# A change to a kernel

A Trainium2 kernel in raw Bass for eight cores. Each change is traced through the code before it is run; then its result is given, and at the end why.

## The inputs

From the reference program:

~~~python
D_MODEL = 1024
BATCH = 16
SEQ = 256
DEPTH = 1
DEC_BATCH = 8
DEC_SEQ = 1024
PAST_LEN = 512
GRID_W = 64
MIX_W = D_MODEL
RET_W = MIX_W // 2
RET_HEADS = 4
RET_HEAD_DIM = RET_W // RET_HEADS
SSD_W = MIX_W - RET_W
SSD_HEAD_DIM = 64
SSD_HEADS = SSD_W // SSD_HEAD_DIM
SSD_GROUPS = 2
SSD_STATE = 128
HEADS_PER_GROUP = SSD_HEADS // SSD_GROUPS
CONV_W = 5
CONV_CH = SSD_W + 2 * SSD_GROUPS * SSD_STATE
CHUNK = 64
D_FF = -(-8 * D_MODEL // (3 * 256)) * 256
ROPE_BASE = 10000.0
EPS = 1e-6
ALPHA = (2.0 * DEPTH) ** 0.25
BETA = (8.0 * DEPTH) ** -0.25
IN_SPLITS = (RET_W, 2 * RET_W, 3 * RET_W, 4 * RET_W, 4 * RET_W + SSD_W, 4 * RET_W + SSD_W + CONV_CH)
IN_COLS = 4 * RET_W + SSD_W + CONV_CH + SSD_HEADS
kernel_name = "hymba_retention_ssd_prefix_flow_step"
def setup_inputs(seed: int = 0) -> dict:
    key = jax.random.key(seed)
    ks = jax.random.split(key, 32)
    f32 = jnp.float32
    nrm = lambda k, shape, s: jax.random.normal(k, shape, f32) * s
    gamma0 = 1.0 - 2.0 ** (-5.0 - np.arange(RET_HEADS))
    logit0 = jnp.asarray(np.log(gamma0 / (1.0 - gamma0)), f32)
    dt_f = jnp.exp(jax.random.uniform(ks[12], (DEPTH, SSD_HEADS), f32, np.log(1e-3), np.log(1e-1)))
    dt_b = jnp.exp(jax.random.uniform(ks[13], (DEPTH, SSD_HEADS), f32, np.log(1e-3), np.log(1e-1)))
    inv_sp = lambda d: d + jnp.log(-jnp.expm1(-d))
    return {
        'x_prompt': nrm(ks[0], (BATCH, SEQ, D_MODEL), 1.0),
        'x_sample': nrm(ks[1], (DEC_BATCH, DEC_SEQ, D_MODEL), 1.0),
        'state_ret': nrm(ks[2], (DEC_BATCH, DEPTH, 2, RET_HEADS, RET_HEAD_DIM, RET_HEAD_DIM), 0.1),
        'state_ssd': nrm(ks[3], (DEC_BATCH, DEPTH, 2, SSD_HEADS, SSD_STATE, SSD_HEAD_DIM), 0.1),
        'c': nrm(ks[4], (DEC_BATCH, D_MODEL), 1.0),
        'c_ctx': nrm(ks[5], (D_MODEL,), 0.5),
        'w_in': nrm(ks[6], (DEPTH, D_MODEL, IN_COLS), D_MODEL ** -0.5),
        'ret_decay_fwd': logit0[None, :] + nrm(ks[7], (DEPTH, RET_HEADS), 0.05),
        'ret_decay_bwd': logit0[None, :] + nrm(ks[8], (DEPTH, RET_HEADS), 0.05),
        'conv_w': nrm(ks[9], (DEPTH, CONV_W, CONV_CH), CONV_W ** -0.5),
        'conv_b': nrm(ks[10], (DEPTH, CONV_CH), 0.02),
        'dt_bias_fwd': inv_sp(dt_f),
        'dt_bias_bwd': inv_sp(dt_b),
        'a_log_fwd': jnp.log(jax.random.uniform(ks[14], (DEPTH, SSD_HEADS), f32, 1.0, 16.0)),
        'a_log_bwd': jnp.log(jax.random.uniform(ks[15], (DEPTH, SSD_HEADS), f32, 1.0, 16.0)),
        'd_skip': 1.0 + nrm(ks[16], (DEPTH, SSD_HEADS), 0.1),
        'ssd_norm_w': 1.0 + nrm(ks[17], (DEPTH, SSD_W), 0.1),
        'w_out': nrm(ks[18], (DEPTH, MIX_W, D_MODEL), BETA * MIX_W ** -0.5),
        'ln1_g': 1.0 + nrm(ks[19], (DEPTH, D_MODEL), 0.05),
        'ln1_b': nrm(ks[20], (DEPTH, D_MODEL), 0.02),
        'w_gate': nrm(ks[21], (DEPTH, D_MODEL, D_FF), D_MODEL ** -0.5),
        'w_up': nrm(ks[22], (DEPTH, D_MODEL, D_FF), D_MODEL ** -0.5),
        'w_down': nrm(ks[23], (DEPTH, D_FF, D_MODEL), BETA * D_FF ** -0.5),
        'ln2_g': 1.0 + nrm(ks[24], (DEPTH, D_MODEL), 0.05),
        'ln2_b': nrm(ks[25], (DEPTH, D_MODEL), 0.02),
        'w_ada': nrm(ks[26], (DEPTH, D_MODEL, 6 * D_MODEL), 0.5 * D_MODEL ** -0.5),
        'b_ada': nrm(ks[27], (DEPTH, 6 * D_MODEL), 0.02),
    }
~~~

## The kernel

This version passes the check below. Parts that the changes do not touch are left out, as marked.

~~~python
import contextlib
import heapq
import math
import numpy as np
import concourse.bass as bass
import concourse.mybir as mybir
from concourse.bass_utils import run_bass_kernel_spmd
F32 = mybir.dt.float32
BF16 = mybir.dt.bfloat16
U8 = mybir.dt.uint8
AF = mybir.ActivationFunctionType
ALU = mybir.AluOpType
SZ = {F32: 4, BF16: 2}
PE, ACT, DVE, POOL, SP = "tensor", "scalar", "vector", "gpsimd", "sync"
ENGS = [PE, ACT, DVE, POOL, SP]
D = 1024
NT = 1536
NTT = 12
INC = 3592
DFF = 2816
EPS = 1e-6
ALPHA = 2.0 ** 0.25
NEG = -32768.0
SEQS = [(0, 8), (8, 2), (10, 2)]
LSC = -0.5 * math.log(128.0)
CONST_BYTES = 5120
TABLE = {AF.Silu: "S", AF.Exp: "E", AF.Ln: "E"}
class Op:
    __slots__ = ("idx", "eng", "fn", "is_dma", "dsem", "dval", "deps", "inc", "cval", "cost", "fin", "npend", "succ", "start",
                 "aps", "table", "prio", "nbytes", "out")
    def __init__(self, idx, eng, fn, is_dma):
        self.idx, self.eng, self.fn, self.is_dma = idx, eng, fn, is_dma
        self.dsem, self.dval, self.deps, self.inc, self.cval = None, 0, [], False, 0
        self.cost, self.fin, self.npend, self.succ = 0.3, 0.0, 0, []
        self.start, self.aps, self.table, self.prio, self.nbytes, self.out = 0.0, None, None, 0.0, 0, False
class Prog:
    def __init__(self, nc):
        self.nc = nc
        self.ops = []
        self.last_w = {}
        self.readers = {}
        self.dma_sems = {}
        self.out_dma_ops = []
        self.last_dma = {}
        self.cellcache = {}
        self.prio = 0.0
# ... lines 47 to 116 left out
    def op(self, eng, fn, reads, writes, cost, table=None):
        o = Op(len(self.ops), eng, fn, False)
        o.cost, o.table, o.prio = cost, table, self.prio
        self.ops.append(o)
        self._record(o, reads, writes)
        return o
    def dma(self, eng, fn, semkey, reads, writes, nbytes, is_output=False, after=()):
        o = Op(len(self.ops), eng, fn, True)
        o.nbytes, o.prio = nbytes, self.prio
        o.cost = 2.5 + nbytes / 290e3
        ent = self.dma_sems.setdefault(semkey, [None, 0])
        ent[1] += 16
        o.dsem, o.dval = semkey, ent[1]
        self.ops.append(o)
        self._record(o, reads, writes)
        extra = list(after)
        prev = self.last_dma.get(semkey)
        if prev is not None:
            extra.append(prev)
        for p in extra:
            if p not in o.deps:
                o.deps.append(p)
        o.deps.sort(key=lambda q: q.idx)
        self.last_dma[semkey] = o
        if is_output:
            self.out_dma_ops.append(o)
        return o
    def schedule(self):
# ... lines 145 to 151 left out
        def lat(d, o):
            if d.is_dma:
                return 0.1
            if d.eng == PE:
                return 0.0 if o.eng == PE and not o.is_dma else 0.35
            if d.eng == o.eng:
                return 0.1
            return 0.22
# ... lines 160 to 175 left out
        def push(o):
            rt = 0.0
            for d in o.deps:
                rt = max(rt, d.fin + lat(d, o))
            ready[o.idx] = rt
            heapq.heappush(pend[o.eng], (rt, o.idx, o))
# ... lines 182 to 185 left out
        while done < n:
# ... lines 187 to 225 left out
            if o.is_dma:
                tcur[e] = st + (0.9 if e == POOL else 0.08)
                s0 = max(tcur[e] + 0.6, pipe[0])
                pipe[0] = s0 + o.nbytes / 290e3
# ... lines 230 to 241 left out
    def emit(self, stack):
# ... lines 243 to 245 left out
        esem = {e: stack.enter_context(nc.semaphore("c_" + e)) for e in ENGS}
        for i, (k, ent) in enumerate(self.dma_sems.items()):
            ent[0] = stack.enter_context(nc.semaphore("d%d" % i))
# ... lines 249 to 251 left out
        def skip(d, o):
            return (not d.is_dma) and d.eng == PE and o.eng == PE and not o.is_dma
# ... lines 254 to 258 left out
        for e in ENGS:
            seenpos = {}
            for o in order[e]:
# ... lines 262 to 269 left out
                for pe_, m in last.items():
                    if seenpos.get(pe_, -1) >= pos[m.idx]:
                        continue
                    seenpos[pe_] = pos[m.idx]
                    m.inc = True
                    lst.append(m)
                need[o.idx] = lst
# ... lines 277 to 282 left out
        seen = {e: {} for e in ENGS}
# ... lines 284 to 302 left out
            def body(eng):
                for o, wl in per_eng[engname]:
                    for sem, val in wl:
                        eng.wait_ge(sem, val)
                    ins = o.fn(eng)
                    if o.is_dma:
                        ins.then_inc(dma_sems[o.dsem][0], 16)
                    elif o.inc:
                        ins.then_inc(esem[engname], 1)
                if engname == SP:
                    for k, v in final_waits.items():
                        eng.wait_ge(dma_sems[k][0], v)
# ... lines 315 to 317 left out
        block.vector(make(DVE))
        block.gpsimd(make(POOL))
        block.sync(make(SP))
TABWAIT = 6.0
CF_IDENT, CF_UTRI, CF_ONES, CF_DELTA, CF_POSF, CF_POSB, CF_TAIL, CF_MSK, CF_COS, CF_SIN = 0, 128, 256, 384, 512, 640, 768, 772, 1060, 2084
CF_N = 3108
CB_IDENT, CB_ONES, CB_N = 0, 128, 256
# ... lines 325 to 355 left out
def build():
    nc = bass.Bass("TRN2", target_bir_lowering=False)
    P = Prog(nc)
    di = lambda name, shape: nc.dram_tensor(name, list(shape), F32, kind="ExternalInput").ap()
    do = lambda name, shape: nc.dram_tensor(name, list(shape), F32, kind="ExternalOutput").ap()
# ... lines 361 to 376 left out
    gscr_d = nc.dram_tensor("gscr", [4, 1024], F32, kind="Internal").ap()
    st = contextlib.ExitStack()
    ARENA = 212800
    arena = nc.alloc_sbuf_tensor("arena", [128, ARENA], U8)
    psum = nc.alloc_psum_tensor("psum", [128, 4096], F32)
    K = 1024
    def V(off, n, dt):
        off = int(off)
        assert off % 4 == 0 and off + n * SZ[dt] <= ARENA, (off, n)
        return arena[:, off:off + n * SZ[dt]].bitcast(dt)
    def PS(b, n=512, off=0):
        return psum[:, b * 512 + off:b * 512 + off + n]
    def fs(ap):
        n = 1
        for d in ap.shape[1:]:
            n *= int(d)
        return n
    def inps(ap):
        return ap.tensor.name == "psum"
    def isap(v):
        return v is not None and not isinstance(v, (int, float))
    def mm(out, lhsT, rhs, start, stop):
        n_ = fs(rhs)
        c = max(0.027, 0.004 + n_ * 0.000414) * (4.0 if rhs.dtype == F32 else 1.0)
        return P.op(PE, lambda e: e.matmul(out, lhsT=lhsT, rhs=rhs, start=start, stop=stop), [lhsT, rhs], [out], c)
    def act(out, in_, func, bias=None, scale=None, accum_out=None):
        kw = {}
        n_ = fs(in_)
        c = (0.164 if inps(in_) else 0.2) + n_ * 0.00084
        if bias is not None:
            kw["bias"] = bias
        if scale is not None:
            kw["scale"] = scale
            c += 0.1 if isap(scale) else 0.0
        if accum_out is not None:
            kw["accum_out"] = accum_out
            c += 0.19
        return P.op(ACT, lambda e: e.activation(out=out, in_=in_, func=func, **kw),
                    [in_] + [v_ for v_ in (bias, scale) if isap(v_)], [out] + ([accum_out] if accum_out is not None else []),
                    c, TABLE.get(func))
    def vcost(eng, out, ins):
        n_ = fs(out)
        if eng == POOL:
            return 0.07 + n_ * 0.00225
        if n_ <= 16:
            return 0.12
        if any(inps(a) for a in ins):
            return 0.15 + n_ * 0.00105
        if all(a.dtype == BF16 for a in list(ins) + [out]):
            return 0.1 + n_ * 0.00085
        return 0.1 + n_ * (0.0015 if len(ins) > 1 else 0.00105)
    def veng(eng):
        return {DVE: DVE, POOL: POOL}[eng]
    def tt(out, in0, in1, op, eng=DVE):
        return P.op(veng(eng), lambda e: e.tensor_tensor(out=out, in0=in0, in1=in1, op=op), [in0, in1], [out],
                    vcost(eng, out, [in0, in1]))
    def ts(out, in0, s1, op0, s2=None, op1=None, eng=DVE):
        if op1 is None:
            return P.op(veng(eng), lambda e: e.tensor_scalar(out=out, in0=in0, scalar1=s1, scalar2=None, op0=op0),
                        [in0] + [v_ for v_ in (s1,) if isap(v_)], [out], vcost(eng, out, [in0]))
        return P.op(veng(eng), lambda e: e.tensor_scalar(out=out, in0=in0, scalar1=s1, scalar2=s2, op0=op0, op1=op1),
                    [in0] + [v_ for v_ in (s1, s2) if isap(v_)], [out], vcost(eng, out, [in0]))
    def stt(out, in0, scalar, in1, op0, op1, accum_out=None):
        kw = {} if accum_out is None else {"accum_out": accum_out}
        return P.op(DVE, lambda e: e.scalar_tensor_tensor(out=out, in0=in0, scalar=scalar, in1=in1, op0=op0, op1=op1, **kw),
                    [in0, in1] + [v_ for v_ in (scalar,) if isap(v_)], [out] + ([] if accum_out is None else [accum_out]),
                    vcost(DVE, out, [in0, in1]))
    def cp(out, in_, eng=DVE):
        return P.op(veng(eng), lambda e: e.tensor_copy(out=out, in_=in_), [in_], [out], vcost(eng, out, [in_]))
    def memset(ap, val, eng=DVE):
        return P.op(veng(eng), lambda e: e.memset(ap, val), [], [ap], vcost(eng, ap, []) * 0.5)
    def recip(out, in_):
        return P.op(DVE, lambda e: e.reciprocal(out=out, in_=in_), [in_], [out], vcost(DVE, out, [in_]))
    def dma(eng, out, in_, key, is_output=False, after=()):
        nb = int(out.shape[0]) * fs(out) * 4
        return P.dma(eng, lambda e: e.dma_start(out=out, in_=in_), key, [in_], [out], nb, is_output, after)
    def bcast_row(off, n):
        return rows_d[0:1, off:off + n].partition_broadcast(128).rearrange("p a n -> p (a n)")
    def tr(out, in_):
        return P.op(PE, lambda e: e.transpose(out=out, in_=in_, identity=ident_f), [in_, ident_f], [out], 0.13)
    SLOT = 8320
# ... lines 458 to 464 left out
    def small(n, dt=F32):
        a = V(m[0], n, dt)
        m[0] += (n * SZ[dt] + 3) // 4 * 4
        assert m[0] <= 5 * K, m[0]
        return a
# ... lines 470 to 503 left out
    BT = V(80 * K, 2 * NT, BF16).rearrange("p (g t) -> p g t", g=2)
    CT = V(86 * K, 2 * NT, BF16).rearrange("p (g t) -> p g t", g=2)
# ... lines 506 to 518 left out
    def ring_load(parts, after=()):
        s = ring_n[0] % 4
        ring_n[0] += 1
        base = o_ring + s * SLOT
        for ip, (src, off_elems, nk, ncol) in enumerate(parts):
            dst = V(base + off_elems * 2, nk * ncol, BF16).rearrange("p (k n) -> p k n", k=nk)
            dma(POOL, dst, src, "ring%d_%d" % (s, ip), after=after)
        return base
    def w_slot(src, c0, ncol=512, after=()):
        base = ring_load([(src[:, c0:c0 + ncol].rearrange("(k p) n -> p k n", p=128), 0, 8, ncol)], after)
        return V(base, 8 * ncol, BF16).rearrange("p (k n) -> p k n", k=8)
    bk = [0]
    bset = [[0, 1, 2, 3]]
    def nb():
        b = bset[0][bk[0] % len(bset[0])]
        bk[0] += 1
        return b
    pk_ = [0]
    def npair(pairs):
        b = pairs[pk_[0] % len(pairs)]
        pk_[0] += 1
        return b
# ... lines 541 to 549 left out
    def x_load(ck, half, after=()):
        t0 = ck * 4 + half * 2
        dst = V(62 * K + t0 * 4 * K, 2048, F32).rearrange("p (j f) -> p j f", j=2)
        return dma(SP, dst, x_d[t0 * 128:(t0 + 2) * 128, :].rearrange("(j p) f -> p j f", p=128), "x%d_%d" % (ck, half), after=after)
    P.prio = 1.5e5
    x_load(0, 0)
# ... lines 556 to 558 left out
    def mod_slot(wv, ft0):
        b = nb()
        for j in range(4):
            for kt in range(8):
                mm(PS(b, 2, j * 2), wv[:, kt, j * 128:(j + 1) * 128], scv3[:, kt, :], kt == 0, kt == 7)
        tt(modT[:, ft0 * 2:(ft0 + 4) * 2].rearrange("p (f c) -> p f c", c=2),
           PS(b, 8).rearrange("p (f c) -> p f c", c=2),
           cols[:, C_BADA + ft0:C_BADA + ft0 + 4].unsqueeze(2).to_broadcast([128, 4, 2]), ALU.add)
    def mod_load(ft0):
        return w_slot(w_ada_d, ft0 * 128)
    wx1 = V(110 * K, 8 * 520, BF16).rearrange("p (k n) -> p k n", k=8)
    def modulate(dst, src, scale, bias):
        nonlocal nn
        if nn % 2 == 0:
            act(dst, src, AF.Identity, bias=bias, scale=scale)
        else:
            ts(dst, src, scale, ALU.mult, s2=bias, op1=ALU.add)
        nn += 1
    def x_transposed(ck, dst):
        nonlocal nn
        for kt in range(8):
            b = nb()
            for j in range(4):
                tr(PS(b, 128, j * 128), xst[ck * 4 + j][:, kt * 128:(kt + 1) * 128])
            if nn % 2 == 0:
                act(dst[:, kt, :], PS(b), AF.Copy)
            else:
                cp(dst[:, kt, :], PS(b))
            nn += 1
    nn = 0
# ... lines 589 to 593 left out
    P.prio = 5e4
    dma(POOL, wBC, w_in_d[:, 3072:3592].rearrange("(k p) n -> p k n", p=128), "wBC")
    bc_op = P.ops[-1]
    dma(POOL, V(1536, 256, BF16), cb_d[:, 0:256], "c1")
    P.prio = 0.0
    xl = [x_load(ck, half, after=[bc_op]) for ck in (1, 2) for half in range(2)]
# ... lines 600 to 612 left out
    def hT_chunk(ck):
        nonlocal nn
        cond = 0 if ck < 2 else 1
        tsl = slice(ck * 512, (ck + 1) * 512)
        if ck > 0:
            x_transposed(ck, xTf[:, :, tsl])
        for kt in range(8):
            if nn % 2 == 0:
                act(hT[:, kt, tsl], xTf[:, kt, tsl], AF.Copy, scale=sc1p3[:, kt, cond:cond + 1])
            else:
                ts(hT[:, kt, tsl], xTf[:, kt, tsl], sc1p3[:, kt, cond:cond + 1], ALU.mult)
            nn += 1
    def shift_h():
# ... lines 626 to 629 left out
        s4 = shb[:].rearrange("p (k s c) -> p k s c", s=2, c=2)
        cp(s4[:, :, 0, :], sh1)
        tt(s4[:, :, 1, :], sh1, s4[:, :, 0, :], ALU.subtract)
        for j in range(4):
            for kt in range(8):
                mm(PS(6, 4, j * 4), wBC[:, kt, j * 128:(j + 1) * 128], shb[:, kt * 4:(kt + 1) * 4], kt == 0, kt == 7)
        p4 = PS(6, 16).rearrange("p (j s c) -> p j s c", j=4, s=2)
        nb3 = nbias[:].rearrange("p (j c) -> p j c", c=2)
        cp(nb3, p4[:, :, 0, :])
        tt(nb3, nb3, p4[:, :, 1, :], ALU.add)
        ts(nbias[:], nbias[:], -1.0, ALU.mult)
# ... lines 641 to 662 left out
    def ret_tables():
        dma(SP, tpos, cf_d[:, CF_DELTA:CF_DELTA + 384], "tpos", after=[xs_op])
        for h in range(4):
            hs = slice(h * 128, (h + 1) * 128)
            ts(e1[:, hs], tpos[:, 0:128], lg[:, h:h + 1], ALU.mult)
            ts(e2[:, hs], tpos[:, 0:128], nlg[:, 4 + h:5 + h], ALU.mult)
        tt(e1, e1, e2, ALU.min)
        act(Dmask, e1, AF.Exp, bias=lscb[:, 0:1])
        for d, dst in ((0, rowF), (1, rowB)):
            for h in range(4):
                act(dst[:, h * 128:(h + 1) * 128], tpos[:, 128 + d * 128:256 + d * 128], AF.Exp, scale=lg[:, d * 4 + h:d * 4 + h + 1])
    def fm_proj(wv, j, ck, b):
        for kt in range(8):
            mm(PS(b), wv[:, kt, j * 128:(j + 1) * 128], hT[:, kt, ck * 512:(ck + 1) * 512], kt == 0, kt == 7)
    def tm_proj(wv, t, b):
        for kt in range(8):
            mm(PS(b), hT[:, kt, t * 128:(t + 1) * 128], wv[:, kt, 0:512], kt == 0, kt == 7)
    XW = 1548
    XOFF = [2, 1030, 1290]
    diagw = V(180 * K, 4 * 5 * 128, BF16).rearrange("p (c j m) -> p c j m", c=4, j=5)
    xbcR = [V(110 * K + 8 * 520 * 2 + i * 3100, XW, BF16) for i in range(4)]
    xsT = [V(186 * K + i * 3 * K, NT, BF16) for i in range(2)]
    def tok2xcol(ck):
        if ck < 2:
            return [(0, 512, XOFF[0] + ck * 512)]
        return [(0, 256, XOFF[1]), (256, 256, XOFF[2])]
    ncv = [0]
    ntb = [0]
    nev = [0]
    def taps(ct):
        for jj in range(5):
            sc_ = cols[:, C_CONVW + ct * 5 + jj:C_CONVW + ct * 5 + jj + 1]
            ts(diagw[:, ct % 4, jj, :], ident_f[:], sc_, ALU.mult, eng=DVE if jj % 2 == 0 else POOL)
    def xbc_proj(wv, j, ct, ck):
        b = nb()
        fm_proj(wv, j, ck, b)
        for (o, n, xc) in tok2xcol(ck):
            if nev[0] % 2 == 0:
                cp(xbcR[ct % 4][:, xc:xc + n], PS(b, n, o))
            else:
                act(xbcR[ct % 4][:, xc:xc + n], PS(b, n, o), AF.Copy)
        nev[0] += 1
    def conv(ct, bias):
        xb = xbcR[ct % 4]
        if ct < 4:
            dst = xsT[ct % 2]
        elif ct < 6:
            dst = BT[:, ct - 4, :]
        else:
            dst = CT[:, ct - 6, :]
        for ck in range(3):
            b = 4 + ncv[0] % 2
            ncv[0] += 1
            for (o, n, xc) in tok2xcol(ck):
                for jj in range(5):
                    mm(PS(b, n, o), diagw[:, ct % 4, jj, :], xb[:, xc + jj - 2:xc + jj - 2 + n], jj == 0, jj == 4)
            act(dst[:, ck * 512:(ck + 1) * 512], PS(b), AF.Silu, bias=bias[0 if ck < 2 else 1])
        if ct < 6:
            for ck in range(3):
                b = 6 + ntb[0] % 2
                ntb[0] += 1
                for j4 in range(4):
                    t = ck * 4 + j4
                    mm(PS(b, 128, j4 * 128), dst[:, t * 128:(t + 1) * 128], ident_b[:], True, True)
                src = PS(b).rearrange("p (t c) -> p t c", t=4)
                if ct < 4:
                    cp(xs_tm[:, ck * 4:ck * 4 + 4, ct * 128:(ct + 1) * 128], src)
                else:
                    act(B_tm[:, ck * 4:ck * 4 + 4, (ct - 4) * 128:(ct - 3) * 128], src, AF.Copy)
    convb = lambda ct: [cols[:, C_CONVB + ct:C_CONVB + ct + 1]] * 2
    def zero_pads(r):
        for (c0_, c1_) in ((0, 2), (1026, 1030), (1286, 1290), (1546, 1548)):
            memset(xbcR[r][:, c0_:c1_], 0.0, eng=POOL)
    for ct in (4, 5, 6, 7):
        taps(ct)
    for ck in range(3):
        hT_chunk(ck)
        for ct in (4, 5, 6, 7):
            xbc_proj(wBC, ct - 4, ct, ck)
    wxs = w_slot(w_in_d, 2560, after=[xl[3]])
    xs_op = P.ops[-1]
    shift_h()
    for t in range(NTT):
        for kt in range(8):
            mm(PS(7, 8, t * 8), hT[:, kt, t * 128:(t + 1) * 128], wBC[:, kt, 512:520], kt == 0, kt == 7)
    cp(dtraw[:], PS(7, 96))
    cwsum = small(4)
    cbias = small(8)
    P.op(DVE, lambda e: e.tensor_reduce(out=cwsum[:], in_=cols[:, C_CONVW + 20:C_CONVW + 40].rearrange("p (c j) -> p c j", j=5),
                                        axis=mybir.AxisListType.X, op=ALU.add), [cols[:, C_CONVW + 20:C_CONVW + 40]], [cwsum[:]], 0.15)
    cb3 = cbias[:].rearrange("p (j c) -> p j c", c=2)
    tt(cb3, nbias[:].rearrange("p (j c) -> p j c", c=2), cwsum[:].unsqueeze(2).to_broadcast([128, 4, 2]), ALU.mult)
    tt(cb3, cols[:, C_CONVB + 4:C_CONVB + 8].unsqueeze(2).to_broadcast([128, 4, 2]), cb3, ALU.subtract)
    for ct in (4, 5, 6, 7):
        for c, c0_, c1_ in ((0, 0, 2), (0, 1026, 1028), (1, 1028, 1030), (1, 1286, 1290), (1, 1546, 1548)):
            cp(xbcR[ct % 4][:, c0_:c1_], nbias[:, (ct - 4) * 2 + c:(ct - 4) * 2 + c + 1].to_broadcast([128, c1_ - c0_]))
        conv(ct, [cbias[:, (ct - 4) * 2 + c:(ct - 4) * 2 + c + 1] for c in range(2)])
    for ct in range(4):
        taps(ct)
        zero_pads(ct)
        for ck in range(3):
            xbc_proj(wxs, ct, ct, ck)
        conv(ct, convb(ct))
    wm24 = w_slot(w_ada_d, 3072, after=[xs_op])
    wz = w_slot(w_in_d, 2048, after=[xs_op])
    wm28 = w_slot(w_ada_d, 3584, after=[xs_op])
    pool_off = [152 * K]
    def pl(n, dt=F32):
        a = V(pool_off[0], n, dt)
        pool_off[0] += n * SZ[dt]
        return a.rearrange("p (b d) -> p b d", b=NTT)
    cstS = V(136 * K, 5120, BF16)
    EXPO = V(146 * K, 576, F32).rearrange("p (b d) -> p b d", b=NTT)
    rsT = V(146 * K + 2304, NT, BF16)
    X, AX, DT, LA, LNDT, CUM, TOT, UU, LL = [pl(192) for _ in range(9)]
    RSRC = pl(384)
    EXPIN = pl(576)
    SPL3 = pl(1152)
    R1 = pl(384)
    H1B = pl(384, BF16)
    assert pool_off[0] <= 177 * K
    dtr3 = dtraw[:].rearrange("p (b h) -> p b h", b=NTT)
    X4 = X.rearrange("p b (d h) -> p b d h", d=2)
    tt(X4, dtr3.unsqueeze(2).to_broadcast([128, NTT, 2, 8]),
       smalls[:, 0:16].rearrange("p (d h) -> p d h", d=2).unsqueeze(1).to_broadcast([128, NTT, 2, 8]), ALU.add)
    act(AX, X, AF.Abs)
    act(AX, AX, AF.Exp, scale=-1.0)
    ts(UU, AX, 1.0, ALU.add)
    act(LL, UU, AF.Ln)
    ts(UU, UU, -1.0, ALU.add, s2=1e-30, op1=ALU.max)
    recip(UU, UU)
    tt(LL, LL, UU, ALU.mult)
    tt(AX, AX, LL, ALU.mult)
    ts(X, X, 0.0, ALU.max)
    tt(DT, X, AX, ALU.add)
    ts(DT, DT, 1e-30, ALU.max)
    tt(LA, DT, nA[:].unsqueeze(1).to_broadcast([128, NTT, 16]), ALU.mult)
    act(LNDT, DT, AF.Ln)
    for b in range(NTT):
        mm(PS(7, 16, b * 16), utri_f[:], LA[:, b, :], True, True)
        mm(PS(7, 16, 192 + b * 16), ones_f[:], LA[:, b, :], True, True)
    cp(CUM, PS(7, 192).rearrange("p (b d) -> p b d", b=NTT))
    cp(TOT, PS(7, 192, 192).rearrange("p (b d) -> p b d", b=NTT))
    cp(RSRC[:, :, 0:8], CUM[:, :, 0:8])
    tt(RSRC[:, :, 8:16], LA[:, :, 8:16], CUM[:, :, 8:16], ALU.subtract)
    tt(RSRC[:, :, 16:24], LNDT[:, :, 0:8], CUM[:, :, 0:8], ALU.subtract)
    tt(RSRC[:, :, 24:32], LNDT[:, :, 8:16], RSRC[:, :, 8:16], ALU.subtract)
    cp(EXPIN[:, :, 0:8], RSRC[:, :, 0:8])
    tt(EXPIN[:, :, 8:16], TOT[:, :, 8:16], RSRC[:, :, 8:16], ALU.add)
    tt(EXPIN[:, :, 16:24], TOT[:, :, 0:8], RSRC[:, :, 16:24], ALU.add)
    cp(EXPIN[:, :, 24:32], RSRC[:, :, 24:32])
    cp(EXPIN[:, :, 32:48], TOT)
    act(EXPO, EXPIN, AF.Exp)
    cp(H1B, RSRC)
    cp(SPL3[:, :, 0:32], H1B)
    tt(R1, RSRC, SPL3[:, :, 0:32], ALU.subtract)
    cp(H1B, R1)
    cp(SPL3[:, :, 32:64], H1B)
    tt(R1, R1, SPL3[:, :, 32:64], ALU.subtract)
    cp(H1B, R1)
    cp(SPL3[:, :, 64:96], H1B)
    for ck in range(3):
        for j in range(4):
            tr(PS(7, 128, j * 128)[0:96, :], SPL3[:, ck * 4 + j, :])
        cp(rsT[0:96, ck * 512:(ck + 1) * 512], PS(7)[0:96, :])
    ret_tables()
    bset[0] = [0, 1, 2]
    dma(SP, cos_t, cf_d[:, CF_COS:CF_COS + 1024], "c4", after=[xs_op])
    dma(SP, sin_t, cf_d[:, CF_SIN:CF_SIN + 1024], "c5", after=[xs_op])
    for t in [8, 9, 10, 11] + list(range(8)):
        b = nb()
        tm_proj(wz, t, b)
        act(z_tm[:, t, :], PS(b), AF.Silu)
    mod_slot(wm24, 24)
    mod_slot(wm28, 28)
    wv_ = w_slot(w_in_d, 1024)
    wm32, wm36 = mod_load(32), mod_load(36)
    for t in [8, 9, 10, 11] + list(range(8)):
        b = nb()
        tm_proj(wv_, t, b)
        act(v_tm[:, t, :], PS(b), AF.Copy)
    mod_slot(wm32, 32)
    mod_slot(wm36, 36)
    ts(sc2p[:], modT[:, 64:80], 1.0, ALU.add)
    tt(scale2[:].rearrange("p (k c) -> p k c", c=2), sc2p[:].rearrange("p (k c) -> p k c", c=2),
       cols[:, C_LN1G:C_LN1G + 8].unsqueeze(2).to_broadcast([128, 8, 2]), ALU.mult)
    tt(bias2[:].rearrange("p (k c) -> p k c", c=2), sc2p[:].rearrange("p (k c) -> p k c", c=2),
       cols[:, C_LN1B:C_LN1B + 8].unsqueeze(2).to_broadcast([128, 8, 2]), ALU.mult)
    tt(bias2[:], bias2[:], modT[:, 48:64], ALU.add)
    nrope = [0]
    def rope_proj(wv, j, ck, dst):
        b = nb()
        fm_proj(wv, j, ck, b)
        if ck == 2:
            act(dst, PS(b), AF.Copy)
            return
        rq = nrope[0] % 2
        nrope[0] += 1
        tA, tB = V(186 * K + rq * 4 * K, 512, F32), V(188 * K + rq * 4 * K, 512, F32)
        tsl = slice(ck * 512, (ck + 1) * 512)
        tt(tA[:], PS(b), cos_t[:, tsl], ALU.mult)
        tt(tB[0:64, :], PS(b)[64:128, :], sin_t[0:64, tsl], ALU.mult)
        tt(tB[64:128, :], PS(b)[0:64, :], sin_t[64:128, tsl], ALU.mult)
        tt(dst, tA[:], tB[:], ALU.add, eng=POOL)
    wq = w_slot(w_in_d, 0)
    wm16, wm20 = mod_load(16), mod_load(20)
    for ck in (2, 0, 1):
        for j in range(4):
            rope_proj(wq, j, ck, qT[:, j, ck * 512:(ck + 1) * 512])
    mod_slot(wm16, 16)
    mod_slot(wm20, 20)
    wk = w_slot(w_in_d, 512)
    wg = w_slot(w_in_d, 1536)
    msk = V(180 * K, 288, F32)
    dma(SP, msk, cf_d[:, CF_MSK:CF_MSK + 288], "cstS", after=[xs_op])
    for d in range(2):
        cp(cstS[:, d * 512:(d + 1) * 512].rearrange("p (h m) -> p h m", h=4),
           msk[:, d * 128:(d + 1) * 128].unsqueeze(1).to_broadcast([128, 4, 128]), eng=POOL)
    cp(cstS[:, 1024:5120].rearrange("p (a m) -> p a m", a=32), msk[:, 256:288].unsqueeze(2).to_broadcast([128, 32, 128]), eng=POOL)
    MF4, MB4 = cstS[:, 0:512], cstS[:, 512:1024]
    selrow = cstS[:, 1024:3072].rearrange("p (a m) -> p a m", a=16)
    selbias = cstS[:, 3072:5120].rearrange("p (d n) -> p d n", d=2)
    wk0 = 146 * K + 2304 + 3072
    WB = [[V(128 * K + i * 4 * K + d * 2 * K, 1024, BF16) for d in range(2)] for i in range(2)]
    tail0 = wk0 + 2048
    assert tail0 <= 154 * K
    dI = V(154 * K, 1024, BF16).rearrange("p (h m) -> p h m", h=8)
    xswB = [[V(156 * K + (d * 2 + i) * K, 512, BF16) for i in range(2)] for d in range(2)]
    SstB = [[V(160 * K + (i * 2 + d) * 2 * K, 512, F32) for d in range(2)] for i in range(2)]
    SvF = [V(168 * K + i * K, 512, BF16) for i in range(2)]
    Rall = V(170 * K, 8 * 512, BF16).rearrange("p (b f) -> p b f", b=8)
    RallP = [V((205 + i) * K, 512, BF16) for i in range(2)]
    def Rv(n, i):
        return Rall[:, i, :] if n == 2 else RallP[n]
    y1B = [V(178 * K + i * 2 * K, 512, F32) for i in range(2)]
    y2t = V(182 * K, 512, F32)
    y2bB = [V(184 * K + i * K, 512, BF16) for i in range(2)]
    for h in range(8):
        ts(dI[:, h, :], ident_f[:], smalls[:, 32 + h:33 + h], ALU.mult)
    def bc8(ap8):
        return ap8.unsqueeze(2).to_broadcast([128, 8, 64])
    def v8(ap512):
        return ap512.rearrange("p (h e) -> p h e", h=8)
    nxsw = [0, 0]
    def state_update(S, d, b, bank, first):
        xw = xswB[d][nxsw[d] % 2]
        nxsw[d] += 1
        tt(v8(xw[:]), v8(xs_tm[:, b, :]), bc8(EXPO[:, b, 16 + d * 8:24 + d * 8]), ALU.mult, eng=POOL)
        for g in range(2):
            mm(PS(bank, 256, g * 256), B_tm[:, b, g * 128:(g + 1) * 128], xw[:, g * 256:(g + 1) * 256], True, True)
        if first:
            cp(S[:], PS(bank))
            return
        tt(v8(S[:]), v8(S[:]), bc8(EXPO[:, b, 32 + d * 8:40 + d * 8]), ALU.mult, eng=POOL)
        tt(S[:], S[:], PS(bank), ALU.add)
    def bwd_chain(n):
        si = seq_order[n]
        t0, nbl = SEQS[si]
        big = nbl == 8
        S = SstB[n % 2][1]
        if big:
            dma(SP, S[:], sssd_d[:, 512:1024], "s0s1")
        for i in range(nbl - 1, -1, -1):
            if big or i < nbl - 1:
                act(Rv(n, i), S[:], AF.Copy)
            if i > 0 or not big:
                state_update(S, 1, t0 + i, 6, not big and i == nbl - 1)
            yield
        if not big:
            dma(SP, ossd_d[si - 1, 1].rearrange("h n e -> n h e"), S[:].rearrange("p (h e) -> p h e", h=8), "ossd%d" % n, True)
        yield
    seq_order = [1, 2, 0]
    nblk = [0]
    kbof = {}
    def stageA(n, i):
        t0, nbl = SEQS[seq_order[n]]
        b = t0 + i
        tok = b * 128
        kb = nblk[0] % 2
        nblk[0] += 1
        kbof[b] = kb
        W = WB[kb]
        for g in range(2):
            mm(PS(5, 128, g * 128), BT[:, g, tok:tok + 128], CT[:, g, tok:tok + 128], True, True)
        for d in range(2):
            Md = MF4 if d == 0 else MB4
            for half in range(2):
                bank = 3 + half
                mm(PS(bank), ident_b[:], Md, True, False)
                mm(PS(bank), rsT[0:96, tok:tok + 128], selbias[0:96, d, half * 512:(half + 1) * 512], False, False)
                for h in range(4):
                    mm(PS(bank, 128, h * 128), selrow[0:96, d * 8 + half * 4 + h, :], rsT[0:96, tok:tok + 128], False, h == 3)
                act(W[d][:, half * 512:(half + 1) * 512], PS(bank), AF.Exp)
        tt(W[0][:], W[0][:], W[1][:], ALU.add)
        tt(W[0].rearrange("p (g q t) -> p g q t", g=2, q=4), W[0].rearrange("p (g q t) -> p g q t", g=2, q=4),
           PS(5, 256).rearrange("p (g t) -> p g t", g=2).unsqueeze(2).to_broadcast([128, 2, 4, 128]), ALU.mult)
    def stageB(n, i):
        si = seq_order[n]
        t0, nbl = SEQS[si]
        big = nbl == 8
        b = t0 + i
        tok = b * 128
        kb = kbof[b]
        Pm = WB[kb][0].rearrange("p (h t) -> p h t", h=8)
        y1 = y1B[kb]
        S = SstB[n % 2][0]
        if big and i == 0:
            dma(SP, S[:], sssd_d[:, 0:512], "s0s0")
        for h in range(8):
            mm(PS(6, 64, h * 64), Pm[:, h, :], xs_tm[:, b, h * 64:(h + 1) * 64], True, False)
            mm(PS(6, 64, h * 64), dI[:, h, :], xs_tm[:, b, h * 64:(h + 1) * 64], False, True)
        hasF = big or i > 0
        hasB = big or i < nbl - 1
        first = True
        if hasF:
            sv = SvF[kb]
            act(sv[:], S[:], AF.Copy)
            for g in range(2):
                mm(PS(7, 256, g * 256), CT[:, g, tok:tok + 128], sv[:, g * 256:(g + 1) * 256], True, True)
            tt(v8(y1[:]), v8(PS(7)), bc8(EXPO[:, b, 0:8]), ALU.mult)
            first = False
        if hasB:
            rv = Rv(n, i)
            for g in range(2):
                mm(PS(7, 256, g * 256), CT[:, g, tok:tok + 128], rv[:, g * 256:(g + 1) * 256], True, True)
            dst = y1 if first else y2t
            tt(v8(dst[:]), v8(PS(7)), bc8(EXPO[:, b, 8:16]), ALU.mult)
        if hasF and hasB:
            tt(PS(6), PS(6), y1[:], ALU.add)
            tt(y1[:], PS(6), y2t[:], ALU.add)
        else:
            tt(y1[:], PS(6), y1[:], ALU.add)
        tt(y1[:], y1[:], z_tm[:, b, :], ALU.mult, eng=POOL)
        act(y2bB[kb][:], y1[:], AF.Square, accum_out=ssqB[kb][:, 0:1])
        act(rstdB[kb][:, 0:1], ssqB[kb][:, 0:1], AF.Ln, bias=epsb[:, 0:1], scale=1.0 / 512.0)
        act(rstdB[kb][:, 0:1], rstdB[kb][:, 0:1], AF.Exp, scale=-0.5)
        act(y2bB[kb][:], y1[:], AF.Copy, scale=rstdB[kb][:, 0:1])
        if i < nbl - 1 or not big:
            state_update(S, 0, b, 7, not big and i == 0)
        if not big and i == nbl - 1:
            dma(SP, ossd_d[si - 1, 0].rearrange("h n e -> n h e"), S[:].rearrange("p (h e) -> p h e", h=8), "ossd%d" % (2 + n), True)
    def stageC(n, i):
        t0, nbl = SEQS[seq_order[n]]
        b = t0 + i
        kb = kbof[b]
        for j in range(4):
            mm(PS(5, 128, j * 128), y2bB[kb][:, j * 128:(j + 1) * 128], ident_b[:], True, True)
        act(oTs[:, b, :], PS(5), AF.Copy)
    blocks = [(n, i) for n in range(3) for i in range(SEQS[seq_order[n]][1])]
    chains = [bwd_chain(n) for n in range(3)]
    for _ in chains[0]:
        pass
    nblocks = len(blocks)
    for step in range(nblocks + 2):
        if step < nblocks:
            stageA(*blocks[step])
        if step == 0:
            for _ in chains[1]:
                pass
        if 1 <= step <= nblocks:
            stageB(*blocks[step - 1])
        if 2 <= step:
            stageC(*blocks[step - 2])
        if step < 4:
            for _ in range(3):
                next(chains[2], None)
    bset[0] = [0, 1, 2, 3]
    for j in range(4):
        rope_proj(wk, j, 2, kT[:, 2, j, :])
    for ck in (0, 1):
        for j in range(4):
            rope_proj(wk, j, ck, kT[:, ck, j, :])
    def g_proj(ck):
        for j in range(4):
            b = nb()
            fm_proj(wg, j, ck, b)
            act(gT[:, ck, j, :], PS(b), AF.Silu)
    wo = []
    for half in range(2):
        c0 = half * 512
        base = ring_load([(w_out_d[0:512, c0:c0 + 512].rearrange("(k p) n -> p k n", p=128), 0, 4, 512)])
        wv = V(base, 8 * 512, BF16).rearrange("p (k n) -> p k n", k=8)
        stg = V((170 + 8 * half) * K, 4 * 512, F32).rearrange("p (k n) -> p k n", k=4)
        dma(SP, stg, w_out_d[512:1024, c0:c0 + 512].rearrange("(k p) n -> p k n", p=128), "wos%d" % half)
        for kt in range(4):
            nwc = cols[:, C_NW + kt:C_NW + kt + 1]
            if kt % 2 == 0:
                act(wv[:, 4 + kt, :], stg[:, kt, :], AF.Copy, scale=nwc)
            else:
                ts(wv[:, 4 + kt, :], stg[:, kt, :], nwc, ALU.mult)
        wo.append(wv)
    rRall = V(128 * K, 8 * 512, BF16).rearrange("p (b f) -> p b f", b=8)
    rS = [V(136 * K + d * 2 * K, 512, F32) for d in range(2)]
    Sb = [V(140 * K + i * K, 512, BF16) for i in range(2)]
    kwB = [[V(142 * K + (d * 2 + i) * K, 512, BF16) for i in range(2)] for d in range(2)]
    ptB = [V(146 * K + i * K, 512, BF16) for i in range(2)]
    qfB = [[V(148 * K + (d * 2 + i) * K, 512, BF16) for i in range(2)] for d in range(2)]
    sqB = [V(152 * K + i * K, 512, BF16) for i in range(2)]
    rsB = [V(154 * K + i * 2 * K, 512, F32) for i in range(2)]
    nkw = [0, 0]
    def v4(ap512):
        return ap512.rearrange("p (h e) -> p h e", h=4)
    def bc4(ap4):
        return ap4.unsqueeze(2).to_broadcast([128, 4, 128])
    def kblk(b):
        o = (b % 4) * 128
        return kT[:, b // 4, :, o:o + 128]
    def ret_update(d, b, first):
        kw = kwB[d][nkw[d] % 2]
        nkw[d] += 1
        kb_ = kblk(b)
        for h in range(4):
            mm(PS(4, 128, h * 128), kb_[:, h, :], ident_b[:], True, True)
        tt(v4(kw[:]), v4(PS(4)), bc4(tailw[:, d * 4:d * 4 + 4]), ALU.mult)
        for h in range(4):
            hs = slice(h * 128, (h + 1) * 128)
            mm(PS(7, 128, h * 128), kw[:, hs], v_tm[:, b, hs], True, True)
        S = rS[d]
        if first:
            cp(S[:], PS(7))
            return
        tt(v4(S[:]), v4(S[:]), bc4(g128[:, d * 4:d * 4 + 4]), ALU.mult, eng=POOL)
        tt(S[:], S[:], PS(7), ALU.add)
    def ret_bwd(si):
        t0, nbl = SEQS[si]
        big = nbl == 8
        if big:
            dma(SP, rS[1][:], sret_d[:, 512:1024], "s0r1")
        for i in range(nbl - 1, -1, -1):
            if big or i < nbl - 1:
                act(rRall[:, i, :], rS[1][:], AF.Copy)
            if i > 0 or not big:
                ret_update(1, t0 + i, not big and i == nbl - 1)
        if not big:
            dma(SP, oret_d[si - 1, 1].rearrange("h p e -> p h e"), v4(rS[1][:]), "oret1", True)
    nret = [0]
    def ret_fwd(si, i):
        t0, nbl = SEQS[si]
        big = nbl == 8
        b = t0 + i
        tok = b * 128
        q_ = nret[0] % 2
        nret[0] += 1
        if big and i == 0:
            dma(SP, rS[0][:], sret_d[:, 0:512], "s0r0")
        qb_ = qT[:, :, tok:tok + 128]
        kb_ = kblk(b)
        hasF = big or i > 0
        hasB = big or i < nbl - 1
        terms = []
        if hasF:
            act(Sb[q_][:], rS[0][:], AF.Copy)
            tt(v4(qfB[0][q_][:]), qb_, v4(rowF[:]), ALU.mult, eng=POOL)
            terms.append((Sb[q_], qfB[0][q_]))
        if hasB:
            tt(v4(qfB[1][q_][:]), qb_, v4(rowB[:]), ALU.mult)
            terms.append((rRall[:, i, :], qfB[1][q_]))
        for h in range(4):
            mm(PS(5, 128, h * 128), kb_[:, h, :], qb_[:, h, :], True, True)
        tt(ptB[q_][:], PS(5), Dmask[:], ALU.mult)
        for h in range(4):
            hs = slice(h * 128, (h + 1) * 128)
            mm(PS(6, 128, h * 128), v_tm[:, b, hs], ptB[q_][:, hs], True, False)
            for n_, (s_, f_) in enumerate(terms):
                mm(PS(6, 128, h * 128), s_[:, hs], f_[:, hs], False, n_ == len(terms) - 1)
        act(sqB[q_][:], PS(6), AF.Square)
        mm(PS(5), ones_b[:], sqB[q_][:], True, True)
        rs = rsB[q_]
        act(rs[:], PS(5), AF.Ln, bias=epsb[:, 0:1], scale=1.0 / 128.0)
        act(rs[:], rs[:], AF.Exp, scale=-0.5)
        tt(rs[:], PS(6), rs[:], ALU.mult)
        gv = gT[:, b // 4, :, (b % 4) * 128:(b % 4) * 128 + 128]
        tt(gv, v4(rs[:]), gv, ALU.mult, eng=POOL)
        if i < nbl - 1 or not big:
            ret_update(0, b, not big and i == 0)
        if not big and i == nbl - 1:
            dma(SP, oret_d[si - 1, 0].rearrange("h p e -> p h e"), v4(rS[0][:]), "oret0", True)
    def gate_rows(which, ft0, dsts):
        cp(gcm[:].rearrange("p (c f) -> p c f", c=2), modT[:, ft0 * 2:ft0 * 2 + 16].rearrange("p (f c) -> p c f", c=2))
        b = nb()
        tr(PS(b, 128)[0:16, :], gcm[:, 0:16])
        gst = V(207 * K, 128, F32)
        cp(gst[0:16, :], PS(b, 128)[0:16, :])
        dma(SP, gscr_d[which * 2:which * 2 + 2, :].rearrange("c (f p) -> (c f) p", p=128), gst[0:16, :], "gs")
        for c in range(2):
            dma(SP, dsts[c], gscr_d[which * 2 + c:which * 2 + c + 1, :].partition_broadcast(128).rearrange("p a n -> p (a n)"),
                "gb%d" % c)
    x1o = [70, 112, 86, 194, 198, 62, 104, 66, 178, 182, 186, 190]
    x1 = [V(o * K, 1024, F32) for o in x1o]
    def residual_stats(t, b0, gateb, junk):
        q = t % 2
        s1, s2, m_, v_, q_, rstd = s1B[q], s2B[q], mB[q], vB[q], qB[q], rstdL[q]
        u = x1[t]
        for half in range(2):
# ... lines 1157 to 1166 left out
    def layer_norm_tile(t, b0, gateb, junk):
        u, m_, rstd = residual_stats(t, b0, gateb, junk)
        nmr = nmrB[t % 2]
        ts(nmr[:, 0:1], m_[:, 0:1], rstd[:, 0:1], ALU.mult, s2=-1.0, op1=ALU.mult)
        act(u[:], u[:], AF.Identity, bias=nmr[:, 0:1], scale=rstd[:, 0:1])
    gate1 = [V(162 * K + c * 4 * K, 1024, F32) for c in range(2)]
    ljunk1 = V(176 * K, 1024, BF16)
    def oT(kt, t):
        if kt < 4:
            return gT[:, t // 4, kt, (t % 4) * 128:(t % 4) * 128 + 128]
        return oTs[:, t, (kt - 4) * 128:(kt - 3) * 128]
    def wout_tile(t):
        dma(SP, x1[t][:], x_t[t], "x1_%d" % (t % 4))
        b0 = npair([0, 2])
        for half in range(2):
            for kt in (4, 5, 6, 7, 0, 1, 2, 3):
                mm(PS(b0 + half), oT(kt, t), wo[half][:, kt, :], kt == 4, kt == 3)
        layer_norm_tile(t, b0, gate1[0 if t < 8 else 1], ljunk1)
    scale23 = scale2[:].rearrange("p (k c) -> p k c", c=2)
    bias23 = bias2[:].rearrange("p (k c) -> p k c", c=2)
    def h2t_chunk(ck):
        cond = 0 if ck < 2 else 1
        for kt in range(8):
            b = nb()
            for j in range(4):
                tr(PS(b, 128, j * 128), x1[ck * 4 + j][:, kt * 128:(kt + 1) * 128])
            modulate(h2T[:, kt, ck * 512:(ck + 1) * 512], PS(b), scale23[:, kt, cond:cond + 1], bias23[:, kt, cond:cond + 1])
# ... lines 1194 to 1197 left out
    def ffn_slot(sl):
        c0 = sl * 256
        base = ring_load([(w_gate_d[:, c0:c0 + 256].rearrange("(k p) n -> p k n", p=128), 0, 8, 256),
                          (w_up_d[:, c0:c0 + 256].rearrange("(k p) n -> p k n", p=128), 2048, 8, 256)])
        return (V(base, 2048, BF16).rearrange("p (k n) -> p k n", k=8), V(base + 4096, 2048, BF16).rearrange("p (k n) -> p k n", k=8))
    def ffn_group(w, ft, ck, pairs):
        jt = ft % 2
        bg = npair(pairs)
        bu = bg + 1
        for bb, wx in ((bg, w[0]), (bu, w[1])):
            for kt in range(8):
                mm(PS(bb), wx[:, kt, jt * 128:(jt + 1) * 128], h2T[:, kt, ck * 512:(ck + 1) * 512], kt == 0, kt == 7)
        s_ = sg[nsg[0] % 2]
        nsg[0] += 1
        act(s_[:], PS(bg), AF.Silu)
        tt(aT[ft][:, ck * 512:(ck + 1) * 512], s_[:], PS(bu), ALU.mult)
# ... lines 1214 to 1246 left out
    for t in [8, 9, 10, 11] + list(range(8)):
        tt(x1[t][:], x1[t][:], lng1[:], ALU.mult, eng=POOL)
        tt(x1[t][:], x1[t][:], lnb1[:], ALU.add, eng=POOL)
    for sl in range(1, 11):
        if sl > 1:
# ... lines 1252 to 1261 left out
    def wd_load(sl):
        nft = 4 if sl < 5 else 2
        src = w_down_d[sl * 512:sl * 512 + nft * 128, :].rearrange("(k p) n -> p k n", p=128)
        if sl in (2, 3):
            base = {2: 74 * K, 3: 92 * K}[sl]
            dma(POOL, V(base, nft * 1024, BF16).rearrange("p (k n) -> p k n", k=nft), src, "wd%d" % sl)
        else:
            base = ring_load([(src, 0, nft, 1024)])
        wvd = V(base, nft * 1024, BF16).rearrange("p (k n) -> p k n", k=nft)
        return [wvd[:, k_, :] for k_ in range(nft)]
# ... lines 1272 to 1281 left out
    def down(t, half, b, fts):
        for ft in fts:
            mm(PS(b), aT[ft][:, t * 128:(t + 1) * 128], wd[ft][:, half * 512:(half + 1) * 512], ft == 0, ft == 21)
    for n_, t in enumerate([8, 9, 10, 11] + list(range(8))):
        b0 = npair([0, 2, 4, 6])
# ... lines 1287 to 1296 left out
        for half in range(2):
            hs = slice(half * 512, (half + 1) * 512)
            stt(u[:, hs], u[:, hs], m_[:, 0:1], lng2[:, hs], ALU.subtract, ALU.mult)
        for half in range(2):
            hs = slice(half * 512, (half + 1) * 512)
            stt(u[:, hs], u[:, hs], rstd[:, 0:1], lnb2[:, hs], ALU.mult, ALU.add)
            if n_ == NTT - 1:
                dma(SP, y_t[t][:, hs], u[:, hs], "ylast%d" % half, True)
        if n_ < NTT - 1:
            dma(SP, y_t[t], u[:], "yout%d" % (n_ % 4), True)
    P.emit(st)
    build.P = P
    return nc
_CACHE = {}
# ... lines 1311 to 1356 left out
def kernel(**inputs):
    if "nc" not in _CACHE:
        _CACHE["nc"] = build()
    nc = _CACHE["nc"]
    maps = _prep_inputs(inputs)
    res = run_bass_kernel_spmd(nc, maps, core_ids=list(range(8)))
    r = res.results
    y_s = np.stack([r[i]["y"][:1024] for i in range(8)], 0)
    y_p = np.concatenate([r[i]["y"][1024:].reshape(2, 256, 1024) for i in range(8)], 0)
    nret = np.concatenate([r[i]["oret"] for i in range(8)], 0)[:, None]
    nssd = np.concatenate([r[i]["ossd"] for i in range(8)], 0)[:, None]
    return (y_p.astype(np.float32), y_s.astype(np.float32), nret.astype(np.float32), nssd.astype(np.float32))
~~~

## The check

Each version is built for the chip and then run in the instruction-level simulator with its race detector on. The run must end, and the outputs must be finite and agree with the reference within bounds. A version can fail by a data race, a semaphore race, a deadlock, NaN or inf, wrong values, a read of memory that it has not written, or a refusal by the build. The simulator fills memory that was never written with NaN and refuses most reads of bytes that still belong to an earlier tile.

## Change 1, to the kernel above

~~~diff
--- before.py
+++ after.py
@@ -878,10 +878,12 @@
     for d in range(2):
         cp(cstS[:, d * 512:(d + 1) * 512].rearrange("p (h m) -> p h m", h=4),
            msk[:, d * 128:(d + 1) * 128].unsqueeze(1).to_broadcast([128, 4, 128]), eng=POOL)
-    cp(cstS[:, 1024:5120].rearrange("p (a m) -> p a m", a=32), msk[:, 256:288].unsqueeze(2).to_broadcast([128, 32, 128]), eng=POOL)
+    RB = [cstS[:, 1024 + i * 2048:3072 + i * 2048] for i in range(2)]
+    for i in range(2):
+        cp(RB[i][0:96, :].rearrange("p (a m) -> p a m", a=16), msk[0:96, 272:288].unsqueeze(2).to_broadcast([96, 16, 128]), eng=POOL)
+        memset(RB[i][96:128, :], 0.0, eng=POOL)
+    memset(rsT[96:128, :], 1.0, eng=POOL)
     MF4, MB4 = cstS[:, 0:512], cstS[:, 512:1024]
-    selrow = cstS[:, 1024:3072].rearrange("p (a m) -> p a m", a=16)
-    selbias = cstS[:, 3072:5120].rearrange("p (d n) -> p d n", d=2)
     wk0 = 146 * K + 2304 + 3072
     WB = [[V(128 * K + i * 4 * K + d * 2 * K, 1024, BF16) for d in range(2)] for i in range(2)]
     tail0 = wk0 + 2048
@@ -942,6 +944,8 @@
         nblk[0] += 1
         kbof[b] = kb
         W = WB[kb]
+        for s in range(3):
+            dma(SP, RB[kb][96 + s:97 + s, :].rearrange("p (a m) -> p a m", a=16), rsT[s * 32:s * 32 + 16, tok:tok + 128], "rb%d_%d" % (kb, s))
         for g in range(2):
             mm(PS(5, 128, g * 128), BT[:, g, tok:tok + 128], CT[:, g, tok:tok + 128], True, True)
         for d in range(2):
@@ -949,9 +953,8 @@
             for half in range(2):
                 bank = 3 + half
                 mm(PS(bank), ident_b[:], Md, True, False)
-                mm(PS(bank), rsT[0:96, tok:tok + 128], selbias[0:96, d, half * 512:(half + 1) * 512], False, False)
-                for h in range(4):
-                    mm(PS(bank, 128, h * 128), selrow[0:96, d * 8 + half * 4 + h, :], rsT[0:96, tok:tok + 128], False, h == 3)
+                c_ = (d * 2 + half) * 512
+                mm(PS(bank), rsT[:, tok:tok + 128], RB[kb][:, c_:c_ + 512], False, True)
                 act(W[d][:, half * 512:(half + 1) * 512], PS(bank), AF.Exp)
         tt(W[0][:], W[0][:], W[1][:], ALU.add)
         tt(W[0].rearrange("p (g q t) -> p g q t", g=2, q=4), W[0].rearrange("p (g q t) -> p g q t", g=2, q=4),
~~~

### Trace

**Step 1. The hunks.**
- Hunk 1: the fill of `cstS[:, 1024:5120]` gives way to two bf16 buffers `RB[i]` of 2048 columns. GpSimd copies `msk[0:96, 272:288]` into rows 0:96, zeroes rows 96:128, and sets `rsT[96:128, :]` to 1.0.
- Hunk 2: `selrow` and `selbias` are removed.
- Hunk 3: `stageA` gains three SP DMAs, SBUF to SBUF, from `rsT[s*32:s*32+16, tok:tok+128]` into row `96+s` of `RB[kb]`, keys `rb{kb}_{s}`.
- Hunk 4: five matmuls per (d, half) into banks 3 and 4 become one, with K = 128.

**Step 2. Bounds.** `RB[0]` is columns 1024:3072 and `RB[1]` is 3072:5120 of `cstS = V(136 * K, 5120, BF16)`. In bytes these are 138K to 142K and 142K to 146K, ending where `EXPO` begins. No space is added. `c_` takes 0, 512, 1024, 1536, and the last slice ends at 2048.

**Step 3. Is the selector the same?** The old fill put `msk` column 256+a into block a of 128 columns. `selrow` was a = 0..15 (columns 256:272) and `selbias` a = 16..31 (columns 272:288). The old rhs `selbias[0:96, d, half*512:...]` started at d*1024 + half*512, which equals `c_ = (d*2+half)*512`. Rows 0:96 of the new rhs therefore hold what the removed bias matmul read, in both buffers.

**Step 4. What `rsT` holds.** `SPL3` columns 0:32, 32:64, 64:96 are three bf16 parts of `RSRC`. After `tr` and `cp(rsT[0:96, ...])`, row s*32+j is part s of `RSRC` column j, along tokens. Columns 0:8 are `CUM` forward, 8:16 are `LA - CUM` backward, and 16:32 are the `LNDT` terms.

**Step 5. Does the row term survive?** The old `mm(PS(bank,128,h*128), selrow[0:96, a, :], rsT[0:96, tok:tok+128])` with a = d*8+half*4+h gave out[m, h*128+n] = sum over k of msk[k, 256+a] * rsT[k, tok+n], the same for every m.
- The DMA writes RB[96+s, a*128+n] = rsT[s*32+a, tok+n] for a = 0..15.
- lhsT rows 96:128 are 1.0, so the new matmul adds the sum over s of rsT[s*32+a, tok+n].
- The block index is c_/128 + h = d*8 + half*4 + h = a, as before.
- Rows 99:128 contribute 1.0 * 0.0.

The two agree when mask column 256+a selects rows a, 32+a, 64+a. `_host_consts` is left out. The printed algebra supports that reading: the forward exponent from source m to target n is CUM[n] + (LNDT[m] - CUM[m]), which is `RSRC` column a along the free axis plus column 16+a along partitions. Backward, column 8+h at n is -(CUM-LA)[n] and column 24+h at m is LNDT[m] + (CUM-LA)[m], again the proper decay. Products with 1.0 summed in fp32 keep the former precision.

**Step 6. Who writes each newly read byte?** `rsT[96:128, :]` is written by the new memset over all 1536 columns, before any `stageA`. `RB[i][96:128]` is zeroed, so no NaN meets the ones. The DMA source rows 0:16, 32:48, 64:80 lie within the 0:96 written by `cp(rsT[0:96, ...])`. `msk` comes from `dma(SP, msk, ..., "cstS")` and is listed as a read of `cp`. Every operand byte has a writer.

**Step 7. Neighbours of `rsT[96:128]`.** `rsT` spans bytes 146K+2304 to 146K+5376. `EXPO` ends at 146K+2304 and `X` starts at 152K, so the memset touches neither. `ptB` at 146K, `qfB` at 148K and `kwB` at 142K reuse these bytes later through `tt`, which records its output as before.

**Step 8. Legality of the DMA.** The destination is [1, 16, 128] on one partition: dim 0 is the partition and the later steps 128 and 1 stay inside the row, 4096 bytes in all. The source is [16, 128] with partitions on dim 0. The Trainium skill, "DMA: Bandwidth & Descriptors", warns that a non-leading SBUF dim stepping whole partitions mis-addresses; here no later dim does so. Both sides hold 2048 bf16 elements in runs of 128, so no cast is needed on SP. Whether `dma_start` accepts ranks 3 and 2 side by side, the Trainium skill does not say. The nearest printed case, the "gs" DMA, has equal shapes on both sides and settles nothing. The question stays open.

**Step 9. Other operands.** The GpSimd operands are all SBUF and start at partitions 0 and 96. The copy reads `msk`, written by DMA, and no new GpSimd instruction reads partitions that a neighbouring one wrote. The matmul has lhsT [128,128], rhs [128,512], both bf16 from partition 0, and fills one bank.

**Step 10. PSUM flags.** `mm(PS(bank), ident_b[:], Md, True, False)` starts the group and writes all 512 columns on 128 partitions. By the Trainium skill, "PSUM — Partial Sum Buffer", a matmul without the first flag adds where the bits are set. The new matmul adds everywhere and carries the stop flag.

**Step 11. The loop by hand.** `blocks` runs b = 8, 9, 10, 11, 0..7 with `kb = nblk % 2`.
- Trip 0: tok 1024, `RB[0]`, keys rb0_0..2 reach 16.
- Trip 1: tok 1152, `RB[1]`, keys rb1_0..2 reach 16.
- Trip 2: tok 1280, `RB[0]` again, value 32.
- Trip 11: b = 7, tok 896, `RB[1]`, value 96.

Can trip 2's DMA overwrite row 96 while trip 0's four matmuls read it? `P.dma(..., [in_], [out], ...)` and `P.op(PE, ..., [lhsT, rhs], [out], c)` both reach `_record`, which keeps `last_w` and `readers`. `skip` drops only pairs with `o.eng == PE and not o.is_dma`, so a DMA after a PE reader keeps its wait. `_record`, `cells` and part of `emit` are left out.

**Step 12. Semaphores.** Each (kb, s) has its own key, and `extra.append(prev)` makes a DMA depend on the previous one of that key, so one transfer per semaphore is in flight. Each adds 16 through `then_inc(..., 16)`. Six semaphores are added; the total cannot be formed from the printed lines.

**Step 13. Removed waits and cycles.** The removed matmuls read `cstS` and `rsT[0:96]`; the new one reads both, so those dependencies remain. All dependencies point to earlier ops in program order, which forms no cycle. The DMA on row 96+s follows the zeroing memset through its recorded write.

**Step 14. Weighing.** No fault follows from the printed lines. The open points rank as: a refusal of the [1,16,128] from [16,128] DMA at build, then the unseen mask columns, then the semaphore count. The riskiest new access is the DMA rewriting `RB[kb][96+s]` two trips later, closed by `self._record(o, reads, writes)` in `dma` together with the `not o.is_dma` term of `skip`. The version is expected to pass.

Verdict before the run: it passes the check (chance of passing: 69 in 100).

### Result

The version failed with a data race.

~~~text
RaceCondition: Serialization hazard (Pool instruction with Q7 core 6 writing SBUF partitions 96-111 then Pool instruction with Q7 core 0 writing SBUF partitions 96-111): the earlier instruction is Pool instruction #46 and engine Pool is only synchronized with Pool instructions through #45 when the current instruction issues; two Q7 cores both reading, or both writing, the same 16 SBUF partitions at the same time can corrupt data and hang the Pool engine (seen on trn2 hardware). Make the Pool engine wait for the earlier instruction's completion before it issues the current one.
Earlier instruction:
I-7741 :  PL Memset out=[dt.bfloat16@arena_set+63580:[[106400, 128], [1, 2]]] mode=Const constant=0  update:S[c_gpsimd]++1
Current instruction:
I-7744 :  PL Memset out=[dt.bfloat16@arena_set+10285056:[[106400, 32], [1, 2048]]] mode=Const constant=0  update:S[c_gpsimd]++1
~~~

## Trying a fix

Pool instruction #46, I-7741, writes two columns on 128 partitions. Its offset 63580 is byte 127160, column 0 of `xbcR[2]` (120960 + 2 * 3100): a `zero_pads` memset, whose core 6 writes partitions 96-111. I-7744 has offset 10285056 = 96 * 106400 + 70656, byte 138K at partition 96: the added `memset(RB[i][96:128, :], 0.0, eng=POOL)` for `RB[0]`. Cores count from the operand's start partition, so core 0 writes 96-111. The two share no byte, so likely no dependency or wait arises, and Pool is synchronized only through #45. `RB[1]` and `rsT[96:128, :]` carry the same slip. A repair must keep Pool operands starting at partition 0, or wait for every earlier Pool instruction. Moving the three memsets to VectorE removes the shifted core mapping and keeps the buffers and the merged matmul.

~~~diff
--- before.py
+++ after.py
@@ -882,6 +882,6 @@
     for i in range(2):
         cp(RB[i][0:96, :].rearrange("p (a m) -> p a m", a=16), msk[0:96, 272:288].unsqueeze(2).to_broadcast([96, 16, 128]), eng=POOL)
-        memset(RB[i][96:128, :], 0.0, eng=POOL)
-    memset(rsT[96:128, :], 1.0, eng=POOL)
+        memset(RB[i][96:128, :], 0.0, eng=DVE)
+    memset(rsT[96:128, :], 1.0, eng=DVE)
     MF4, MB4 = cstS[:, 0:512], cstS[:, 512:1024]
     wk0 = 146 * K + 2304 + 3072
~~~

The added Pool instructions that remain are the copies into `RB[i][0:96, :]`, which start at partition 0 on both operands, so each core keeps its own partitions. The memsets have no SBUF inputs and still record their writes, so the row DMAs and the matmuls wait for them. No space or DMA semaphore is added. The remaining risks are the left-out mask columns and a fault in the row DMAs that the early stop hid; both look smaller than the chance of a pass. Chance of passing: 85 in 100.

The patched version passed the check.

The pass confirms that moving the three memsets to VectorE cures the fault; the patched version was not run on a chip. GpSimd gives up those fills. The moves for `RB[1]` and `rsT` were not tested alone, and that their readers wait rests on the left-out `_record`. The patch takes the first of the two ways that the fix named: the printed Pool compute operands that remain all start at partition 0. The second, to "wait for every earlier Pool instruction", is stricter than the rule. A wait that covers the earlier Pool writes to partitions 96-127 made by other cores is enough when a memset issues, but later Pool writes to those partitions by other cores must then wait for the memset.

## Why change 1 failed

The rule comes from the message: two Q7 cores must not both read, or both write, the same 16 partitions at once; the two offsets show that it holds at different bytes too. Core *k* serves partitions 16k to 16k+15 only of an operand that starts at partition 0. The printed Pool compute instructions did so before the change, `zero_pads` included, so each core met its own partitions in queue order. The message reports the harm as seen on trn2; a chip was not run.

The trace in hindsight. Step 9 went wrong. It noted that the operands "start at partitions 0 and 96", then closed with "no new GpSimd instruction reads partitions that a neighbouring one wrote". It tested reads after writes only, and assumed that writes to different bytes of one partition group are independent and that the serving core does not change with the start partition.

Two things were printed. These memsets were the only printed Pool compute instructions not starting at partition 0. They also have an empty read list, and their writes share no byte with `zero_pads`, so `schedule` could place them beside such unrelated work, neighbours that no step visited.

Step 7 is partly false. Of the three buffers that it names, only `qfB` overlaps `rsT`; `ptB` ends at 148K, and `kwB` reuses the bytes of `RB[1]`. The open question of step 8 closes for the build and the check, since the patched version keeps that DMA and passes. Step 14 named the DMA on `RB[kb][96+s]` as the riskiest new access and left the memsets out, and its expectation of a pass was wrong. The run of the patched version showed no second fault.

To carry over. When the operand of a GpSimd compute instruction starts at a partition that makes another core serve 16 partitions which an earlier GpSimd instruction used, check the wait between them. If both write those partitions, or both read them, the later one must wait for the completion of the earlier one, even when the bytes differ. A dependency tracker that goes by overlapping bytes adds no such wait.
